# A change to a kernel

A Trainium2 kernel in raw Bass. Each change is traced through the code before it is run; then its result is given, and at the end why.

## The inputs

From the reference program:

~~~python
D_MODEL = 1024
BATCH = 1
SEQ = 256
DEPTH = 2
EPS = 1e-6
ROPE_THETA = 10000.0
MIX_WIDTH = 1024
RET_HEADS = 4
RET_HEAD_DIM = 128
RET_WIDTH = RET_HEADS * RET_HEAD_DIM
RET_CHUNK = 128
HGRN_HEADS = 4
HGRN_DK = 128
HGRN_DV = 128
HGRN_WIDTH = HGRN_HEADS * HGRN_DK
HGRN_CHUNK = 64
AB_IN = 4 * RET_WIDTH + 4 * HGRN_WIDTH
SB_HEADS = 4
SB_HEAD_DIM = 128
SB_WIDTH = SB_HEADS * SB_HEAD_DIM
DIFF_HEADS = 4
DIFF_QK_DIM = 64
DIFF_V_DIM = 128
DIFF_WIDTH = DIFF_HEADS * DIFF_V_DIM
CD_IN = 3 * SB_WIDTH + 3 * DIFF_WIDTH
Q_BLOCK = 128
N_GROUPS = 4
EXPERTS_PER_GROUP = 8
N_EXPERTS = N_GROUPS * EXPERTS_PER_GROUP
TOP_K = 2
EXPERT_FF = 512
ROW_BLOCK = 256
kernel_name = "hybrid_ret_hgrn2_stickbreak_diffattn_hiermoe"
F32 = jnp.float32
~~~

The reference program's inputs, by name, type and shape:

~~~text
x: float32 [1, 256, 1024]
positions: int32 [1, 256]
norm_mix: float32 [2, 1024]
norm_ffn: float32 [2, 1024]
w_in_ab: float32 [1, 1024, 4096]
w_out_ab: float32 [1, 1024, 1024]
ret_gnorm: float32 [1, 4, 128]
hgrn_lb_logits: float32 [3, 512]
hgrn_onorm: float32 [1, 4, 128]
w_in_cd: float32 [1, 1024, 3072]
w_out_cd: float32 [1, 1024, 1024]
diff_qnorm: float32 [1, 64]
diff_knorm: float32 [1, 64]
diff_lam_q1: float32 [1, 64]
diff_lam_k1: float32 [1, 64]
diff_lam_q2: float32 [1, 64]
diff_lam_k2: float32 [1, 64]
diff_subln: float32 [1, 128]
router_group_w: float32 [2, 1024, 4]
router_group_b: float32 [2, 4]
router_expert_w: float32 [2, 1024, 32]
router_expert_b: float32 [2, 32]
w_gate: float32 [2, 32, 1024, 512]
w_up: float32 [2, 32, 1024, 512]
w_down: float32 [2, 32, 512, 1024]
~~~

## The kernel

This version passes the check below. Parts that the changes do not touch are left out, as marked.

~~~python
from contextlib import ExitStack
import math
import numpy as np
import concourse.bass as bass
from concourse import mybir
ALU = mybir.AluOpType
ACT = mybir.ActivationFunctionType
F32 = mybir.dt.float32
I32 = mybir.dt.int32
AX = mybir.AxisListType.X
P = 128
SEQ = 256
D = 1024
LOG_EXP = "natural_log_exp_and_others"
TC = SEQ // P
KC = D // P
HEADS = 4
HD = 128
GROUP_W = HEADS * HD
# ... lines 20 to 23 left out
N_GROUPS = 4
PER_GROUP = 8
N_EXPERTS = N_GROUPS * PER_GROUP
FF = 512
FC = FF // P
TILE = 4
SLOTS = P // TILE
# ... lines 31 to 49 stand in the diff
GROUPS = 6
OVER_BUFFERS = RING // 2
SCRATCH = 1024
BIG = 1e30
LAM_INIT = 0.8 - 0.6 * math.exp(-0.3 * 1)
# ... lines 55 to 60 left out
TRI = 384
# ... lines 62 to 68 left out
ROOTS = ((2, 2), (20, 8), (28, 8), (2, 2), (2, 2), (44, 16), (44, 16), (44, 8), (2, 2))
def shape_constants():
    p = np.arange(P)[:, None]
    f128, f256 = np.arange(P)[None, :], np.arange(SEQ)[None, :]
    parts = {}
    inv = [1.0 / (np.float32(10000.0) ** (np.arange(0, d, 2, dtype=np.float32) / np.float32(d))) for d in (128, 64)]
    parts["gain_cols"] = np.zeros((P, 2 * KC))
# ... lines 76 to 91 stand in the diff
    where, at = {}, 0
    for name, a in parts.items():
        where[name] = (at, at + a.shape[1])
        at += a.shape[1]
    return np.ascontiguousarray(np.concatenate([a.astype(np.float32) for a in parts.values()], 1)), where
# ... lines 97 to 103 left out
def build(nc, t, where, const_width, stop_after=4):
    with ExitStack() as ctx:
        def sb(name, shape, dt=F32):
            return ctx.enter_context(nc.sbuf_tensor(name, shape, dt))
        def sem(name):
            return ctx.enter_context(nc.semaphore(name))
# ... lines 110 to 133 stand in the diff
            a, b = where[name]
            if b <= KEPT_CONSTS:
                return consts[:, a:b]
# ... lines 137 to 143 stand in the diff
        kT = part("mix", 1024, "p (h t) -> p h t", h=HEADS)
        q2T = part("mix", 1024, "p (h t) -> p h t", h=HEADS)
# ... lines 146 to 150 left out
        cumf = part("mix", 1024, "p (h t) -> p h t", h=HEADS)
        tmp = part("mix", 1024)
        st2 = part("mix", HEADS * TRI, "p (h n) -> p h n", h=HEADS)
        by_head = lambda a: a.rearrange("p (h t) -> p h t", h=HEADS)
        h_halves = h[:, :, :, :].rearrange("p a b s -> p a (b s)")
# ... lines 156 to 162 stand in the diff
        h_flat = h[:, :, :, :].rearrange("p a b s -> p (a b s)")
        sta = h_flat[:, 0:HEADS * TRI].rearrange("p (h n) -> p h n", h=HEADS)
        sbe = h_flat[:, HEADS * TRI:(HEADS + 1) * TRI]
        sbz = part("mix1", 2 * TRI, "p (b n) -> p b n", b=2)
        sbl = part("mix1", TRI)
# ... lines 168 to 174 left out
        selw = sb("selw", [P, TC, P])[:, :, :]
        spread = sb("spread", [P, TC, P])[:, :, :]
# ... lines 177 to 183 stand in the diff
        wtab = sb("wtab", [P, TC, N_EXPERTS + TILE])[:, :, :]
        picked = sb("picked", [P, TC, N_EXPERTS])[:, :, :]
        xT = mixed[:, 0, :].rearrange("p (c s) -> p c s", c=KC)
# ... lines 187 to 206 stand in the diff
                 "levels_ready", "scores_done", "st_ready", "pv_done", "sq_out", "out_used",
                 "roped", "turned", "turned_sb", "val_ready", "gate_sig", "gated", "mix_turned", "mixT_ready",
# ... lines 209 to 213 left out
        S = {n: sem(n) for n in names}
        proj_used = [sem(f"proj_used{i}") for i in range(2)]
        unit_landed = [sem(f"unit_landed{i}") for i in range(RING + WIDE)]
        over_landed = {(l, i): sem(f"over{l}_landed{i}") for l in range(2) for i in range(OVER_BUFFERS)}
        MOE_NAMES = ["sel_ready", "gathered", "xT_ready", "sig_ready", "act_ready",
                     "turned", "actT_ready", "y_ready", "y_half", "spread_done", "round_done",
                     "turn", "used", "placed"]
        M = {l: {n: sem(f"moe{l}_{n}") for n in MOE_NAMES} for l in range(2)}
        block = ctx.enter_context(nc.Block())
# ... lines 223 to 230 stand in the diff
            return unit_base(layer) + UNITS_IN[layer] + UNITS_OUT
        def unit_place(layer, n):
# ... lines 233 to 243 left out
        def last_use(layer, place):
            return max(i + 1 for i in range(unit_base(layer), moe_base(layer) + n_moe) if in_turn[i][2] == place)
# ... lines 246 to 252 left out
        def and_wait(eng, instruction, signal, value):
            instruction.then_inc(signal, 1)
            eng.wait_ge(signal, value)
        def proj(g):
            return psum[:, 2 * (g % 2):2 * (g % 2) + 2, :]
        def wait_projected(eng, n):
            eng.wait_ge(S["unit_used"], n if n <= UNITS_IN[0] else unit_base(1) + n - UNITS_IN[0])
        def flat(a):
            return a.rearrange("p a b -> p (a b)")
        def heads(a):
            return a.rearrange("p c (h d) -> p c h d", h=HEADS)
        @block.sync
        def _(sp):
# ... lines 266 to 269 left out
            def load_expert_unit(layer, u):
                quad, matrix, j = u // PER_QUAD, u // TILE % MATRICES, u % TILE
                w, rows = (("w_gate", KC), ("w_up", KC), ("w_down", FC))[matrix]
                if u == n_moe - 1:
                    n = expert_unit(layer, u)
                    sp.wait_ge(S["unit_used"], unit_free(layer, n))
                    for b, signal in enumerate((S["half_landed"], unit_landed[unit_place(layer, n)])):
                        sp.dma_start(slot(layer, n)[:, b * HALF:(b + 1) * HALF],
                                     t["quarters"][layer, 2, j, :, b * HALF:(b + 1) * HALF]).then_inc(signal, 16)
                elif (quad, matrix) in QUARTERED:
                    load_unit(layer, expert_unit(layer, u), lambda s: s, t["quarters"][layer, matrix, j])
                else:
                    src = t[w][layer, quad * TILE + j].rearrange("(p c) n -> p (c n)", c=rows)
                    load_unit(layer, expert_unit(layer, u), lambda s: s, src)
            def group_source(layer, quad, j):
                w, rows = (("w_gate", KC), ("w_up", KC), ("w_down", FC))[j // 2]
                part_ = slice((j % 2) * (rows // 2), (j % 2 + 1) * (rows // 2))
# ... lines 287 to 289 left out
            sp.dma_start(x[:, 0, :], x_in[:, 0, :]).then_inc(S["x_first_landed"], 16)
            sp.dma_start(consts[:, 0:FIRST_CONSTS], t["consts"][:, 0:FIRST_CONSTS]).then_inc(S["first_landed"], 16)
            sp.dma_start(x[:, 1, :], x_in[:, 1, :]).then_inc(S["x_second_landed"], 16)
            def load_in(layer, n):
                load_unit(layer, n, lambda s: s, t["w_in"][layer * UNITS_IN[0] + n])
            for b, signal in enumerate((S["begin_landed"], unit_landed[unit_place(0, 0)])):
# ... lines 296 to 302 stand in the diff
            sp.dma_start(masks0, t["consts"][:, KEPT_CONSTS:LAYER1_CONSTS]).then_inc(S["masks0_landed"], 16)
            for which, name in enumerate(("ret_gnorm", "hgrn_onorm")):
                sp.dma_start(retg[:, which, :], t[name].rearrange("a h d -> a (h d)").broadcast_to([P, GROUP_W])).then_inc(
# ... lines 306 to 333 stand in the diff
                with sp.If(count > SLOTS):
                    sp.wait_ge(S["unit_used"], mb + n_moe)
                    m = M[layer]
                    def over_group(n, quad, j):
                        if not (isinstance(n, int) and n == 0 and j < OVER_BUFFERS):
                            sp.wait_ge(m["used"], n * GROUPS + (j + 1 - OVER_BUFFERS))
                        sp.dma_start(group_buffer(j % OVER_BUFFERS), group_source(layer, quad, j)).then_inc(
# ... lines 341 to 354 left out
            for b in range(2):
                for tc in range(TC):
                    cols = slice(b * 512, (b + 1) * 512)
                    sp.wait_ge(S["finished"], 4 + 2 * b + tc + 1)
                    sp.dma_start(out[:, tc, cols], x[:, tc, cols]).then_inc(S["stored"], 16)
            sp.wait_ge(S["stored"], 16 * 2 * TC)
        ACC, GATE, UP, YB = 0, 4, 5, 6
        def wait_matrices(eng, layer, rnd, i, matrices):
            if isinstance(rnd, int):
                eng.wait_ge(S["unit_used"], i * PER_QUAD + (moe_base(layer) + matrices * TILE))
            else:
                eng.wait_ge(M[layer]["used"], (rnd - 1) * (QUADS * GROUPS) + i * GROUPS + 2 * matrices)
        def keep_busy(pe, times, bank, left, right):
# ... lines 368 to 377 stand in the diff
                               start=False, stop=False, skip_group_check=True)
            return mm
        def moe_pe(pe, layer, over, rnd):
            m = M[layer]
            n17, n16 = rnd * (QUADS + 1), rnd * QUADS
# ... lines 383 to 411 left out
            def matrix(i, matrix, out, inp, rows, width, halfway=lambda: None, quarterway=lambda: None):
# ... lines 413 to 417 left out
                last = (i, matrix) == (QUADS - 1, 2)
                for c in range(rows - per if last else rows):
                    if c == rows // 2:
                        halfway()
                    if c == rows // 4:
# ... lines 423 to 429 stand in the diff
                            if not quartered and c == 0 and n == 0:
                                wait_unit(pe, layer, units[e])
                            slots = slice(e * SLOTS, (e + 1) * SLOTS)
                            unit, at = (units[c // per], (e * per + c % per) * width) if quartered else (units[e], c * width)
# ... lines 434 to 436 left out
                            if not quartered and c == rows - 1 and n == width // 512 - 1:
                                mm.then_inc(S["unit_used"], 1)
                    if quartered and (c + 1) % per == 0:
# ... lines 440 to 446 stand in the diff
            if over:
                gather()
            else:
                gather_chunks(0, 2, YB + 1).then_inc(S["gather_begun"], 1)
# ... lines 451 to 453 left out
            def quad(i, last=False):
                first = not over and i == 0
                if first:
                    pe.wait_ge(S["xT_begun"], layer + 1)
                else:
# ... lines 459 to 467 stand in the diff
                matrix(i, 1, UP, xT, KC, FF)
                pe.wait_ge(m["sel_ready"], n17 + i + 2)
                gather(1 if last else KC // 2)
                pe.wait_ge(m["act_ready"], n16 + i + 1)
# ... lines 472 to 487 left out
            def last_half(n):
                if n == 0:
                    pe.wait_ge(S["half_landed"], 16 * (layer + 1))
                else:
                    wait_unit(pe, layer, expert_unit(layer, n_moe - 1))
                for e in range(TILE):
                    slots = slice(e * SLOTS, (e + 1) * SLOTS)
                    at = n * HALF + e * 512
                    mm = pe.matmul(psum[slots, YB + n, :], actT[:, FC - 1, slots],
                                   slot(layer, expert_unit(layer, n_moe - 1))[:, at:at + 512], start=False, stop=True)
# ... lines 498 to 504 stand in the diff
                last_half(1).then_inc(S["unit_used"], 1)
                with pe.Fori(0, OVER_ROUNDS) as r:
                    moe_pe(pe, layer, 1, r + 1)
                pe.wait_ge(m["y_ready"], 2 * QUADS * OVER_ROUNDS + y_all)
# ... lines 509 to 521 left out
        def moe_act(act, layer, over, rnd):
            m = M[layer]
            n17, n16 = rnd * (QUADS + 1), rnd * QUADS
# ... lines 525 to 534 left out
            def act_quad(i, last=False):
# ... lines 536 to 545 left out
                nc.scalar.copy(y_sb[:, 0:512], psum[:, YB, :]).then_inc(m["y_ready"], 1)
                if last:
                    wait_matrices(act, layer, rnd, i, 3)
                    nc.scalar.copy(y_sb[:, 512:1024], psum[:, YB + 1, :]).then_inc(m["y_ready"], 1)
            keep_gathered(n17 + 1, first=not over)
            with act.Fori(0, QUADS if over else QUADS - 1) as i:
# ... lines 552 to 560 stand in the diff
            STEPS = 1
# ... lines 562 to 583 left out
            def dve_quad(i, last=False):
# ... lines 585 to 596 left out
                if not last:
                    wait_matrices(dve, layer, rnd, i, 3)
                    nc.vector.tensor_copy(y_sb[:, 512:1024], psum[:, YB + 1, :]).then_inc(m["y_ready"], 1)
# ... lines 600 to 603 left out
        def add_experts(dve, layer):
            for n in range(2):
# ... lines 606 to 612 stand in the diff
            roots_asked.append((col, count))
# ... lines 614 to 620 left out
        def take_root(act, turn):
            col, count = ROOTS[len(roots_taken)]
# ... lines 623 to 679 left out
        def by_row(dst, banks):
            return nc.vector.tensor_tensor(dst.rearrange("p (h t) -> p h t", t=SEQ),
                                           flat(banks).rearrange("p (h t) -> p h t", t=SEQ),
                                           inv_row.unsqueeze(1).broadcast_to([P, HEADS, SEQ]), ALU.mult)
# ... lines 684 to 706 left out
        def _(pe):
# ... lines 708 to 776 left out
            def project_out(layer, meanwhile):
                for half in range(2):
# ... lines 779 to 793 left out
                    mm.then_inc(S["unit_used"], 1)
            def route_and_experts(layer):
# ... lines 796 to 804 stand in the diff
                start_sums(pe, layer, (0,))
# ... lines 806 to 813 stand in the diff
                mm = pe.matmul(psum[:, 5, 32:64], ones[:, 0:P], picked[:, 0, :], start=False, stop=True, skip_group_check=True)
# ... lines 815 to 819 left out
            pe.wait_ge(S["filler_ready"], 1)
# ... lines 821 to 834 left out
            def scores_hgrn(hd):
                pe.wait_ge(S["near_ready"], 1)
                bank = next_scores()
                def at(t):
# ... lines 839 to 843 left out
                for width, x_level in reversed(list(zip(LEVELS, levels))):
                    for lo in range(0, SEQ, 2 * width):
                        mid = lo + width
                        cols = at(mid) if width < P else P
# ... lines 848 to 894 left out
            def stick_sums(hd):
                pe.wait_ge(S["stick_l"], hd + 1)
                if hd >= 1:
# ... lines 898 to 906 stand in the diff
                    pe.wait_ge(S["diff_in"], hd)
# ... lines 908 to 929 left out
            def stick_attend():
                pe.wait_ge(S["val_ready"], 4)
                pe.wait_ge(S["stick_a"], HEADS)
                for hd in range(HEADS):
                    cols = slice(hd * HD, (hd + 1) * HD)
                    at = (hd % 2) * SEQ
                    bank = MIX_BANKS[1][1] + hd // 2
                    pe.matmul(psum[:, bank, at:at + SEQ], val[:, 0, cols], sta[:, hd, 0:SEQ], start=True, stop=False,
                              skip_group_check=True)
                    mm = pe.matmul(psum[:, bank, at + P:at + SEQ], val[:, 1, cols], sta[:, hd, SEQ:TRI], start=False, stop=True,
                                   skip_group_check=True)
# ... lines 941 to 965 left out
        def _(act):
# ... lines 967 to 1039 left out
            nc.scalar.activation(tmp, flat(psum[:, 4:6, :]), ACT.Square).then_inc(S["sq_out"], 1)
# ... lines 1041 to 1043 left out
            scaled(flat(qT), 7, ACT.Sigmoid).then_inc(S["gate_sig"], 1)
            finish_mixer(0)
            route(0)
            moe_act(act, 0, 0, 0)
# ... lines 1048 to 1055 stand in the diff
                act.wait_ge(S["turned_sb"], 5)
                nc.scalar.copy(small[0:1, 61:62], small[0:1, 60:61]).then_inc(proj_used[1], 1)
# ... lines 1058 to 1069 left out
            def diff_exp(hd):
                act.wait_ge(S["diff_max"], hd + 1)
                s = dss[:, hd % 2]
                at = 16 * (hd % 2)
# ... lines 1074 to 1079 left out
            def diff_keep(hd):
                act.wait_ge(S["diff_turned"], hd + 1)
                nc.scalar.copy(diff_aT[:, hd, :], psum[:, TURN_BANKS[hd], 0:TRI]).then_inc(S["diff_aT"], 1)
            diff_squares(0)
# ... lines 1084 to 1089 stand in the diff
            diff_exp(1)
            diff_exp(2)
# ... lines 1092 to 1116 left out
        def _(pool):
# ... lines 1118 to 1128 left out
        def _(dve):
            turn = InTurn(dve, S["dve_turn"])
            V = nc.vector
            def finish_mixer(layer):
                dve.wait_ge(S["mix_turned"], 2 * layer + 2)
                keep_mixT(layer, 1, V.tensor_copy).then_inc(S["mixT_ready"], 1)
                for tc in range(TC):
                    if tc == 0:
                        dve.wait_ge(S["out_first"], layer + 1)
                    else:
                        dve.wait_ge(S["unit_used"], moe_base(layer))
                    V.tensor_tensor(x[:, tc, :], x[:, tc, :], flat(psum[:, OUT_BANK[layer] + 2 * tc:OUT_BANK[layer] + 2 * tc + 2, :]),
                                    ALU.add).then_inc(S["added"], 1)
# ... lines 1142 to 1148 stand in the diff
                norm_root(dve, turn, 2 * layer + 1)
            def rope_by_head(src, dst, width, cols, t1, t2):
# ... lines 1151 to 1164 stand in the diff
                inverse_root(dve, V.tensor_scalar(r, r, 1.0 / width, EPS, ALU.mult, ALU.add), turn, col, count)
                return r
# ... lines 1167 to 1273 left out
            turn(V.tensor_tensor(lbw[:, 0, :], lbt[:, 0, :], lb4, ALU.mult))
            turn(V.tensor_scalar(lbw[:, 1, :], lbw[:, 0, :], -1.0, 1.0, ALU.mult, ALU.add))
# ... lines 1276 to 1281 stand in the diff
            wait_projected(dve, 1)
            and_wait(dve, by_row(tmp, proj(0)), S["f_scaled"], 1)
            V.memset(small[:, 4:5], 0.0).then_inc(proj_used[0], 1)
            dve.wait_ge(S["f_sig"], 1)
            for hd in range(HEADS):
                cols = slice(hd * SEQ, (hd + 1) * SEQ)
                V.tensor_scalar(tmp[:, cols], tmp[:, cols], lbw[:, 1, hd:hd + 1], lbw[:, 0, hd:hd + 1], ALU.mult, ALU.add)
                r = V.tensor_scalar(k2T[:, hd, :], cumf[:, hd, :], lbw[:, 1, hd:hd + 1], None, ALU.mult)
            turn(r)
            and_wait(dve, V.tensor_scalar(tmp, tmp, F_FLOOR, None, ALU.max), S["f_ready"], 1)
# ... lines 1292 to 1298 stand in the diff
                            sub[:, :, SUB // 2 - 1].unsqueeze(2).broadcast_to([P, HEADS * NSUB, SUB]),
                            ALU.subtract).then_inc(S["mid_in"], 1)
# ... lines 1301 to 1316 left out
            V.tensor_tensor(flat(near_q), flat(near_q), flat(q2T), ALU.mult).then_inc(S["near_ready"], 1)
# ... lines 1318 to 1321 left out
                r.then_inc(S["levels_ready"], 1)
# ... lines 1323 to 1329 stand in the diff
                dve.wait_ge(S["scores_done"], k + 1)
                V.tensor_tensor(dst, psum[:, 4 + k % 2, 0:TRI], table, ALU.mult).then_inc(S["st_ready"], 1)
            def silu_gate(g, dst):
                dve.wait_ge(S["gate_sig"], g - 5)
                for tc in range(TC):
                    part_ = dst[:, tc * 512:(tc + 1) * 512]
# ... lines 1336 to 1357 left out
            for hd in range(HEADS):
                if hd >= 2:
                    dve.wait_ge(S["pv_done"], hd - 1)
# ... lines 1361 to 1369 stand in the diff
            gated_norm(1, 4, GROUP_W)
# ... lines 1371 to 1374 left out
            moe_dve(dve, 0, 0, 0, gates)
# ... lines 1376 to 1389 stand in the diff
            def stick_in(hd):
# ... lines 1391 to 1404 left out
            def qk_norm_rope(n):
# ... lines 1406 to 1410 left out
                by = lambda a: a.rearrange("p c (h d) -> p c h d", d=64)
                y = tmp1.rearrange("p (c n d) -> p c n d", c=TC, d=64)
                and_wait(dve, V.tensor_tensor(y, by(proj(g)), r.rearrange("p (c n) -> p c n", c=TC).unsqueeze(3)
                                              .broadcast_to([P, TC, 8, 64]), ALU.mult), proj_used[g % 2], 5)
# ... lines 1415 to 1421 stand in the diff
                s = dss[:, hd % 2]
                and_wait(dve, V.scalar_tensor_tensor(s, psum[:, 6:8, 0:TRI], -SCALE_DIFF,
                                                     const("causal_add").unsqueeze(1).broadcast_to([P, 2, TRI]),
                                                     ALU.mult, ALU.subtract), S["diff_in"], hd + 1)
                at = 8 + 16 * (hd % 2)
                V.tensor_reduce(small[:, at:at + 2], s[:, :, 0:P], AX, ALU.min)
                V.tensor_reduce(small[:, at + 2:at + 4], s[:, :, P:TRI], AX, ALU.min).then_inc(S["diff_max"], 1)
            def diff_out(hd):
# ... lines 1430 to 1433 left out
                at = 12 + 16 * (hd % 2)
# ... lines 1435 to 1444 left out
            def diff_norm():
# ... lines 1446 to 1451 left out
                for tc in range(TC):
                    r = V.tensor_tensor(mixed[:, tc, GROUP_W:D].rearrange("p (h d) -> p h d", d=HD),
                                        mixed[:, tc, GROUP_W:D].rearrange("p (h d) -> p h d", d=HD),
# ... lines 1455 to 1461 stand in the diff
            diff_in(0)
# ... lines 1463 to 1487 left out
PARAMS = ["x", "norm_ffn", "ret_gnorm", "hgrn_onorm", "w_gate", "w_up", "w_down"]
def laid_out(inputs):
    put = {n: np.ascontiguousarray(inputs[n]) for n in PARAMS}
    w_in, w_out = [], []
    for layer, pair in enumerate(("ab", "cd")):
# ... lines 1493 to 1495 left out
        for half in OUT_ORDER[layer]:
# ... lines 1497 to 1502 left out
    last = slice(N_EXPERTS - TILE, N_EXPERTS)
    put["quarters"] = np.stack([np.stack([quarters(inputs["w_gate"][l, :TILE], KC), quarters(inputs["w_up"][l, last], KC),
                                          quarters(inputs["w_down"][l, last], FC)]) for l in range(2)])
# ... lines 1506 to 1522 stand in the diff
    import concourse.bacc as bacc
    from concourse.bass_utils import run_bass_kernel_spmd
    nc = bacc.Bacc("TRN2", target_bir_lowering=False, num_devices=1, dynamic_dma_scratch_size=SCRATCH)
    consts, where = shape_constants()
# ... lines 1527 to 1532 stand in the diff
    t["out"] = nc.dram_tensor("out", (1, SEQ, D), F32, kind="ExternalOutput").ap()
# ... lines 1534 to 1536 left out
~~~

## The check

Each version is built for the chip and then run in the instruction-level simulator with its race detector on. The run must end, and the outputs must be finite and agree with the reference within bounds. A version can fail by a data race, a semaphore race, a deadlock, NaN or inf, wrong values, a read of memory that it has not written, or a refusal by the build. The simulator fills memory that was never written with NaN and refuses most reads of bytes that still belong to an earlier tile. The race detector takes semaphore waits and drains, with what follows from them, as order. Queue order serves between TensorE's matmuls and transposes, except in the row-tile case below; on another engine it does not order a compute instruction's write after an earlier compute instruction's read, whatever the distance. It also counts as data races, when nothing orders them, two engines on one PSUM bank and 32-partition quadrant, reads included; two matmuls from different row tiles of one tiling mode into one bank and quadrant; and two Pool instructions in which different Q7 cores both read or both write the same 16 partitions, the cores being counted from each operand's start partition. A wait on an engine's compute instruction covers its earlier compute instructions. Most reads of SBUF or PSUM bytes last written under another tensor's name are refused, padding included.

## Change 1, to the kernel above

~~~diff
--- before.py
+++ after.py
@@ -31,19 +31,19 @@
 QUADS = N_EXPERTS // TILE
 OVER_ROUNDS = SEQ // SLOTS - 1
 FIRST_CONSTS = 2 * KC + P + 96
-KEPT_CONSTS = FIRST_CONSTS + 2 * P + SEQ + 32 + N_EXPERTS
+KEPT_CONSTS = FIRST_CONSTS + 2 * P + 32 + N_EXPERTS + 2 * 36
 N_SMALL = 2
-TABLES = (("lbt", (3, HEADS)), ("dg", (2, 64)), ("dlam", (4, 64)), ("subln", (HD,)), ("gcol", (2, KC)), ("rw", (2, KC, 36)),
-          ("rb", (2, 36)))
+TABLES = ((("lbt", (3, HEADS)), ("gcol", (KC,)), ("rw", (KC, 36))),
+          (("dg", (2, 64)), ("dlam", (4, 64)), ("subln", (HD,)), ("gcol", (KC,)), ("rw", (KC, 36))))
 RING = 6
-WIDE = 5
+WIDE = 6
 UNIT = 4096
 HALF = UNIT // 2
 UNITS_IN = (8, 6)
 UNITS_OUT = 2
-PLACES_IN = ((0, 1, 2, 3, 4, 5, 0, 1), (2, 3, 4, 5, 0, 1))
-PLACES_OUT = (2, 3)
-PLACES_MOE = (4, 5, 0, 1, 6, 7, 8, 9, 2, 3, 10)
+PLACES_IN = ((0, 1, 2, 3, 4, 5, 0, 1), (4, 5, 0, 1, 2, 3))
+PLACES_OUT = ((2, 3), (4, 5))
+PLACES_MOE = ((4, 5, 0, 1, 2, 3, 10, 11, 6, 7, 8, 9), (0, 1, 2, 3, 4, 5, 10, 11, 6, 7, 8, 9))
 MATRICES = 3
 PER_QUAD = MATRICES * TILE
 QUARTERED = ((0, 0), (QUADS - 1, 1), (QUADS - 1, 2))
@@ -76,16 +76,17 @@
     parts["ident"] = (p == f128)
     parts["inv_freq"] = np.broadcast_to(np.concatenate(inv)[None, :], (P, 96))
     parts["before"] = (p < f128)
-    parts["from_on"] = (p >= f128)
-    parts["ones"] = np.ones((P, SEQ))
+    parts["ones"] = np.ones((P, P))
     parts["iota"] = np.broadcast_to(np.arange(1, SLOTS + 1)[None, :], (P, SLOTS))
     parts["falling"] = np.broadcast_to((N_EXPERTS - np.arange(N_EXPERTS))[None, :], (P, N_EXPERTS))
+    parts["router_b"] = np.zeros((P, 2 * 36))
     le = np.concatenate([p <= f256, p <= f128], 1)
     lt = np.concatenate([p < f256, p < f128], 1)
     rel = np.concatenate([f256 - p, f128 - p], 1).astype(np.float64)
     parts["decay"] = np.concatenate(
         [np.where(rel >= 0, (1 - 2.0 ** (-5 - h)) ** np.maximum(rel, 0), 0.0) * SCALE for h in range(HEADS)], 1)
     parts["causal_scale"] = le * SCALE
+    parts["from_on"] = (p >= f128)
     parts["strict_add"] = np.where(lt, 0.0, -BIG)
     low = p >= f128
     parts["causal_add"] = np.where(np.concatenate([low, np.ones((P, P), bool), low], 1), 0.0, -BIG)
@@ -110,24 +111,28 @@
         ring = sb("ring", [P, RING, UNIT])
         wide = sb("wide", [P, WIDE * UNIT])
         consts = sb("consts", [P, KEPT_CONSTS])
-        x = sb("x", [P, TC, D])
         h = sb("h", [P, TC, KC, P])
         mixed = sb("mixed", [P, TC, D])
         small = sb("small", [P, 96])
         pos_i = sb("pos_i", [P, TC], I32)
-        rope = sb("rope", [P, 2, TC, 96])
+        rope_kept = sb("rope_kept", [P, 2, TC, 32])
         psum = ctx.enter_context(nc.psum_tensor("psum", [P, 8, 512], F32))
-        arena_w = (WIDE - 1) * UNIT
+        arena_w = (WIDE - 2) * UNIT
+        BORDERS = {"last": arena_w, "final": arena_w + UNIT, "final0": arena_w + UNIT, "final1": arena_w + UNIT}
         taken = {}
         def part(who, width, shape=None, **dims):
             a = taken.get(who, 0)
             taken[who] = a + width
-            assert taken[who] <= (arena_w, UNIT)[who == "last"], (who, taken)
-            a += arena_w * (who == "last")
+            assert taken[who] <= (UNIT if who in BORDERS else arena_w), (who, taken)
+            a += BORDERS.get(who, 0)
             v = wide[:, a:a + width]
             return v.rearrange(shape, **dims) if shape else v
         hT = part("last", KC * SEQ, "p (c t) -> p c t", c=KC)
         gain = part("last", D)
+        x = part("final", TC * D, "p (c d) -> p c d", c=TC)
+        taken["final0"] = taken["final1"] = taken["final"]
+        rope = part("final0", 2 * TC * 96, "p (a c d) -> p a c d", a=2, c=TC)
+        scan_ones = part("final0", SEQ)
         def flat_pair(a):
             return a.rearrange("p a b -> p (a b)")
         def const(name):
@@ -137,7 +142,8 @@
             tables, start = (masks0, KEPT_CONSTS) if b <= LAYER1_CONSTS else (masks1, LAYER1_CONSTS)
             return tables[:, a - start:b - start]
         gain_cols = const("gain_cols").rearrange("p (l c) -> p l c", l=2)
-        ident, before, from_on = const("ident"), const("before"), const("from_on")
+        rb = const("router_b").rearrange("p (l n) -> p l n", l=2)
+        ident, before = const("ident"), const("before")
         ones = const("ones")
         sin_t, cos_t = rope[:, 0], rope[:, 1]
         qT = part("mix", 1024, "p (h t) -> p h t", h=HEADS)
@@ -156,7 +162,7 @@
         levels = [by_head(h_halves[:, 0, :]), by_head(h_halves[:, 1, :])]
         levels += [part("mix", 1024, "p (h t) -> p h t", h=HEADS) for _ in range(2)]
         near_q = part("last", 1024, "p (h t) -> p h t", h=HEADS)
-        LAYER1_CONSTS = where["strict_add"][0]
+        LAYER1_CONSTS = where["from_on"][0]
         masks0 = part("mix", LAYER1_CONSTS - KEPT_CONSTS)
         retg = part("mix", 2 * GROUP_W, "p (a n) -> p a n", a=2)
         taken["mix1"] = keep_mix
@@ -177,7 +183,7 @@
         sig = sb("sig", [P, FF])[:, :]
         y_sb = sb("y_sb", [P, D])[:, :]
         near_k = by_head(y_sb)
-        rt = sb("rt", [P, 512])[:, :]
+        rt = mixed[:, 1, 0:FF]
         diag = sel
         inv_row = flat_pair(selw)
         rank = sb("rank", [P, TC, N_EXPERTS + TILE])[:, :, :]
@@ -187,20 +193,21 @@
         act_h = mixed[:, 1, 0:FF].rearrange("p (c s) -> p c s", c=FC)
         actT = mixed[:, 1, FF:2 * FF].rearrange("p (c s) -> p c s", c=FC)
         lbw = sb("lbw", [P, 4, HEADS])
-        tables = sb("tables", [P, sum(math.prod(shape) for _, shape in TABLES)])
-        def table(wanted, names="abc"):
+        tables = [part(f"final{l}", sum(math.prod(shape) for _, shape in TABLES[l])) for l in range(2)]
+        def table(l, wanted, names="abc"):
             at = 0
-            for name, shape in TABLES:
+            for name, shape in TABLES[l]:
                 if name == wanted:
-                    v = tables[:, at:at + math.prod(shape)]
+                    v = tables[l][:, at:at + math.prod(shape)]
                     if len(shape) == 1:
                         return v
                     dims = " ".join(names[:len(shape)])
                     return v.rearrange(f"p ({dims}) -> p {dims}", **dict(zip(names, shape)))
                 at += math.prod(shape)
-        lbt, dg, dlam, subln, gcol, rw, rb = (table(name) for name, _ in TABLES)
+        lbt, dg, dlam, subln = table(0, "lbt"), table(1, "dg"), table(1, "dlam"), table(1, "subln")
+        gcol, rw = [[table(l, name) for l in range(2)] for name in ("gcol", "rw")]
         over_i = sb("over_i", [P, 2], I32)
-        names = ["small_landed", "begin_landed", "gather_begun", "xT_begun", "half_landed", "x_first_landed", "x_second_landed", "first_landed", "pos_landed", "lb_landed", "masks0_landed", "masks_landed", "consts_landed", "filler_ready", "gain_landed", "gain_used", "unit_used", "stored",
+        names = ["small_landed", "tables_landed", "sums_started", "begin_landed", "gather_begun", "xT_begun", "half_landed", "x_first_landed", "x_second_landed", "first_landed", "pos_landed", "lb_landed", "masks0_landed", "masks_landed", "consts_landed", "filler_ready", "gain_landed", "gain_used", "unit_used", "stored",
                  "act_turn", "dve_turn", "rope_args", "rope_ready", "pos_ready",
                  "squares", "normed", "x_start_turned", "hT_first", "hT_second", "hT_third", "diag_ready", "row_done", "f_scaled", "q_scaled", "lb_in", "lb_exp",
                  "f_sig", "f_ready", "f_log", "cum_ready", "q_sig", "mid_in", "mid_exp", "level_in", "level_exp", "near_ready",
@@ -223,8 +230,8 @@
         n_moe = QUADS * PER_QUAD
         in_turn = []
         for l in range(2):
-            in_turn += [(l, n, p) for n, p in enumerate(PLACES_IN[l] + PLACES_OUT)]
-            in_turn += [(l, UNITS_IN[l] + UNITS_OUT + u, PLACES_MOE[u % len(PLACES_MOE)]) for u in range(n_moe)]
+            in_turn += [(l, n, p) for n, p in enumerate(PLACES_IN[l] + PLACES_OUT[l])]
+            in_turn += [(l, UNITS_IN[l] + UNITS_OUT + u, PLACES_MOE[l][u % (RING + WIDE)]) for u in range(n_moe)]
         def unit_base(layer):
             return layer * (UNITS_IN[0] + UNITS_OUT + n_moe)
         def moe_base(layer):
@@ -296,7 +303,7 @@
                 sp.dma_start(slot(0, 0)[:, b * HALF:(b + 1) * HALF], t["w_in"][0, :, b * HALF:(b + 1) * HALF]).then_inc(signal, 16)
             sp.dma_start(pos_i[:, :], t["positions"]).then_inc(S["pos_landed"], 16)
             sp.dma_start(consts[:, FIRST_CONSTS:], t["consts"][:, FIRST_CONSTS:KEPT_CONSTS]).then_inc(S["consts_landed"], 16)
-            sp.dma_start(tables[:, :], t["tables"]).then_inc(S["lb_landed"], 16)
+            sp.dma_start(tables[0], t["tables0"]).then_inc(S["lb_landed"], 16)
             load_in(0, 1)
             load_in(0, 2)
             load_in(0, 3)
@@ -306,28 +313,36 @@
                     S["small_landed"], 16)
             for layer in range(2):
                 base = unit_base(layer)
-                for n in range(4 if layer == 0 else 0, UNITS_IN[layer]):
+                if layer == 1:
+                    for n in range(4):
+                        load_in(layer, n)
+                    sp.wait_ge(S["unit_used"], last_use(0, RING + WIDE - 1))
+                    sp.dma_start(tables[1], t["tables1"]).then_inc(S["tables_landed"], 16)
+                    sp.wait_ge(S["gain_used"], 1)
+                    sp.wait_ge(S["unit_used"], last_use(0, RING + WIDE - 2))
+                sp.dma_start(gain[:, :], t["norm_ffn"][layer:layer + 1, :].broadcast_to([P, D])).then_inc(S["gain_landed"], 16)
+                for n in range(4, UNITS_IN[layer]):
                     load_in(layer, n)
                 if layer == 1:
                     sp.wait_ge(S["finished"], 2 * TC)
                     sp.dma_start(masks1, t["consts"][:, LAYER1_CONSTS:]).then_inc(S["masks_landed"], 16)
-                if layer == 1:
-                    sp.wait_ge(S["gain_used"], 1)
-                    sp.wait_ge(S["unit_used"], last_use(0, RING + WIDE - 1))
-                sp.dma_start(gain[:, :], t["norm_ffn"][layer:layer + 1, :].broadcast_to([P, D])).then_inc(S["gain_landed"], 16)
                 for n in range(UNITS_OUT):
                     load_unit(layer, UNITS_IN[layer] + n, lambda s: s, t["w_out"][layer * UNITS_OUT + n])
                 mb = moe_base(layer)
-                for u in range(4):
+                for u in range(TILE):
                     load_expert_unit(layer, u)
                 sp.wait_ge(S["gated"], 2 + layer)
                 if layer == 1:
                     sp.wait_ge(S["mix_turned"], 4)
-                for u in range(4, 10):
+                for u in (8, 9, 10, 11, 4, 5):
                     load_expert_unit(layer, u)
                 sp.wait_ge(S["logits_done"], layer + 1)
                 sp.wait_ge(S["normed"], TC * (layer + 1))
-                for u in range(10, n_moe):
+                load_expert_unit(layer, 6)
+                sp.wait_ge(S["sums_started"], layer + 1)
+                sp.wait_ge(S["squares"], TC * (2 * layer + 2))
+                load_expert_unit(layer, 7)
+                for u in range(RING + WIDE, n_moe):
                     load_expert_unit(layer, u)
                 sp.wait_ge(S["route_ready"], layer + 1)
                 count = sp.value_load(over_i[0:1, layer:layer + 1], min_val=0, max_val=SEQ)
@@ -368,10 +383,10 @@
             for _ in range(times):
                 pe.matmul(psum[:, bank, 0:SEQ], left, right, start=True, stop=True, skip_group_check=True)
         def start_sums(pe, layer, banks):
-            pe.wait_ge(M[layer]["y_ready"], 2)
             for b in banks:
-                pe.matmul(psum[:, ACC + b, :], spread[:, 0, :], y_sb[:, 0:512], start=True, stop=False,
-                          skip_group_check=True)
+                mm = pe.matmul(psum[:, ACC + b, :], ident, x[:, b // 2, (b % 2) * 512:(b % 2 + 1) * 512], start=True, stop=False,
+                               skip_group_check=True)
+            return mm
         def spread_back(pe, tc, halves=(0, 1)):
             for n in halves:
                 mm = pe.matmul(psum[:, ACC + 2 * tc + n, :], spread[:, tc, :], y_sb[:, 512 * n:512 * (n + 1)],
@@ -423,7 +438,7 @@
                         quarterway()
                     if quartered and c % per == 0:
                         if last and c > 0:
-                            keep_busy(pe, 3, UP, ident, ones)
+                            keep_busy(pe, 3, UP, ident, consts[:, 0:SEQ])
                         wait_unit(pe, layer, units[c // per])
                     for n in range(width // 512):
                         for e in range(TILE):
@@ -440,7 +455,7 @@
                         mm.then_inc(S["unit_used"], 1)
             pe.wait_ge(m["sel_ready"], n17 + 1)
             if over:
-                pe.wait_ge(m["y_ready"], 2 * (n16 + 1))
+                pe.wait_ge(m["y_ready"], 2 * n16)
             else:
                 pe.wait_ge(S["normed"], TC * (layer + 1))
             count = None
@@ -459,9 +474,10 @@
                     pe.wait_ge(m["xT_ready"], (n17 + i) * 2 + 1)
                 matrix(i, 0, GATE, xT, KC, FF, halfway=lambda: pe.wait_ge(m["xT_ready"], (n17 + i) * 2 + 2),
                        quarterway=gather_rest if first else lambda: None)
-                pe.wait_ge(m["y_ready"], 2 * (n16 + i + 1))
-                for tc in range(TC):
-                    spread_back(pe, tc)
+                if not first:
+                    pe.wait_ge(m["y_ready"], 2 * (n16 + i))
+                    for tc in range(TC):
+                        spread_back(pe, tc)
                 if not last:
                     up_and_down(i)
             def up_and_down(i, last=False):
@@ -498,7 +514,7 @@
                 return mm
             def spread_half(n, tc):
                 spread_back(pe, tc, (n,)).then_inc(m["spread_done"], 1)
-            y_all = 2 * (QUADS + 1)
+            y_all = 2 * QUADS
             with pe.If(count > SLOTS):
                 up_and_down(QUADS - 1, last=True)
                 last_half(0).then_inc(m["y_half"], 1)
@@ -552,9 +568,6 @@
                 act_quad(i)
             if not over:
                 act_quad(QUADS - 1, last=True)
-        def clear_outputs(layer):
-            nc.vector.memset(y_sb, 0.0).then_inc(M[layer]["y_ready"], 1)
-            nc.vector.memset(flat(spread), 0.0).then_inc(M[layer]["y_ready"], 1)
         def moe_dve(dve, layer, over, rnd, after_one_hots=None):
             m = M[layer]
             n17, n16 = rnd * (QUADS + 1), rnd * QUADS
@@ -606,7 +619,7 @@
                 for tc in range(TC):
                     part_ = x[:, tc, 512 * n:512 * (n + 1)]
                     dve.wait_ge(M[layer]["spread_done"], 2 * n + tc + 1)
-                    nc.vector.tensor_tensor(part_, part_, psum[:, ACC + 2 * tc + n, :], ALU.add).then_inc(S["finished"], 1)
+                    nc.vector.tensor_copy(part_, psum[:, ACC + 2 * tc + n, :]).then_inc(S["finished"], 1)
         roots_asked, roots_taken = [], []
         def inverse_root(dve, instruction, turn, col, count):
             assert ROOTS[len(roots_asked)] == (col, count)
@@ -796,9 +809,9 @@
                 def logits(tc):
                     for c in range(KC):
                         mm = pe.matmul(psum[:, 4, tc * 36:(tc + 1) * 36], hT[:, c, tc * P:(tc + 1) * P],
-                                       rw[:, layer, c, :], start=c == 0, stop=c == KC - 1)
+                                       rw[layer][:, c, :], start=c == 0, stop=c == KC - 1)
                     return mm
-                pe.wait_ge(S["router_ready"], 2)
+                pe.wait_ge(S["router_ready"], layer + 1)
                 pe.wait_ge(S["xT_first"], layer + 1)
                 logits(0)
                 turn_x(pe, layer, 1)
@@ -806,8 +819,8 @@
                 pe.wait_ge(S["xT_second"], layer + 1)
                 pe.wait_ge(S["xT_third"], layer + 1)
                 logits(1).then_inc(S["logits_done"], 1)
-                start_sums(pe, layer, (1, 2, 3))
-                keep_busy(pe, 5, 7, ident, ones)
+                start_sums(pe, layer, (1, 2, 3)).then_inc(S["sums_started"], 1)
+                keep_busy(pe, 5, 7, ident, consts[:, 0:SEQ])
                 pe.wait_ge(S["picked_ready"], layer + 1)
                 both = picked.rearrange("p c e -> p (c e)")
                 pe.matmul(psum[:, 5, 0:64], before, both, start=True, stop=False, skip_group_check=True)
@@ -898,9 +911,9 @@
                     pe.wait_ge(S["stick_arg"], hd)
                 else:
                     pe.wait_ge(S["diff_aT"], 2)
-                pe.matmul(psum[:, 5, 0:SEQ], from_on, sbl[:, 0:SEQ], start=True, stop=False, skip_group_check=True)
+                pe.matmul(psum[:, 5, 0:SEQ], const("from_on"), sbl[:, 0:SEQ], start=True, stop=False, skip_group_check=True)
                 pe.matmul(psum[:, 5, P:SEQ], ones[:, 0:P], sbl[:, SEQ:TRI], start=False, stop=True, skip_group_check=True)
-                mm = pe.matmul(psum[:, 5, SEQ:TRI], from_on, sbl[:, SEQ:TRI], start=True, stop=True, skip_group_check=True)
+                mm = pe.matmul(psum[:, 5, SEQ:TRI], const("from_on"), sbl[:, SEQ:TRI], start=True, stop=True, skip_group_check=True)
                 mm.then_inc(S["stick_r"], 1)
             def diff_scores(hd):
                 if hd >= 1:
@@ -1048,8 +1061,6 @@
             take_over_rounds(0)
             nc.scalar.preload_act_table_set(LOG_EXP)
             begin_act(act, turn, 1)
-            act.wait_ge(S["lam_dot"], 1)
-            nc.scalar.activation(small[:, 40:42], small[:, 40:42], ACT.Exp).then_inc(S["lam_exp"], 1)
             def keep_keys():
                 wait_projected(act, 12)
                 nc.scalar.copy(flat(kT), flat(proj(11))).then_inc(S["turned_sb"], 1)
@@ -1084,6 +1095,8 @@
             take_root(act, turn)
             diff_squares(1)
             keep_turned(q2T, 3)
+            act.wait_ge(S["lam_dot"], 1)
+            nc.scalar.activation(small[:, 40:42], small[:, 40:42], ACT.Exp).then_inc(S["lam_exp"], 1)
             take_root(act, turn)
             keep_turned(k2T, 4)
             diff_exp(0)
@@ -1142,7 +1155,6 @@
                     if tc == 0:
                         V.memset(wtab.rearrange("p c e -> p (c e)"), 0.0)
                         V.memset(rank.rearrange("p c e -> p (c e)"), 0.0)
-                        clear_outputs(layer)
                 dve.wait_ge(S["added"], 2 * layer + 2)
                 dve.wait_ge(S["x_turned"], TC * layer + 2)
                 keep_xT(layer, 1, slice(1, 2), V.tensor_copy).then_inc(S["xT_third"], 1)
@@ -1151,14 +1163,16 @@
                 half = width // 2
                 n = GROUP_W // width
                 x1, x2 = src[:, :, :, 0:half], src[:, :, :, half:width]
-                for_all = lambda tab: tab[:, :, cols].unsqueeze(2).broadcast_to([P, TC, n, half])
-                c, s = for_all(cos_t), for_all(sin_t)
+                for_all = lambda tab: tab.unsqueeze(2).broadcast_to([P, TC, n, half])
+                c, s = for_all(cols[:, 1]), for_all(cols[:, 0])
                 turn(V.tensor_tensor(t1, x1, c, ALU.mult))
                 turn(V.tensor_tensor(t2, x2, s, ALU.mult))
                 turn(V.tensor_tensor(dst[:, :, :, 0:half], t1, t2, ALU.subtract))
                 turn(V.tensor_tensor(t1, x2, c, ALU.mult))
                 turn(V.tensor_tensor(t2, x1, s, ALU.mult))
                 return V.tensor_tensor(dst[:, :, :, half:width], t1, t2, ALU.add)
+            def gain_router(l):
+                V.tensor_tensor(rw[l], rw[l], gcol[l].unsqueeze(2).broadcast_to([P, KC, 36]), ALU.mult).then_inc(S["router_ready"], 1)
             def inverse_rms(squares, col, count, width):
                 r = small[:, col:col + count]
                 turn(V.tensor_reduce(r, squares, AX, ALU.add))
@@ -1276,6 +1290,8 @@
             dve.wait_ge(S["rope_ready"], 1)
             turn(V.tensor_tensor(cos_t, cos_t, cos_t, ALU.mult))
             turn(V.tensor_scalar(cos_t, cos_t, -2.0, 1.0, ALU.mult, ALU.add))
+            turn(V.memset(scan_ones, 1.0))
+            turn(V.tensor_copy(rope_kept[:, :, :, :], rope[:, :, :, 64:96]))
             by_ret = rope[:, :, :, 0:64]
             turn(V.tensor_tensor(by_ret, by_ret, small[:, 2:4].unsqueeze(1).unsqueeze(3).broadcast_to([P, 2, TC, 64]), ALU.mult))
             keep_row(dve, turn, 0)
@@ -1292,7 +1308,7 @@
             dve.wait_ge(S["f_log"], 1)
             dve.wait_ge(S["consts_landed"], 16)
             for hd in range(HEADS):
-                r = V.tensor_tensor_scan(cumf[:, hd, :], ones, tmp[:, hd * SEQ:(hd + 1) * SEQ], 0.0, ALU.mult, ALU.add)
+                r = V.tensor_tensor_scan(cumf[:, hd, :], scan_ones, tmp[:, hd * SEQ:(hd + 1) * SEQ], 0.0, ALU.mult, ALU.add)
             and_wait(dve, r, S["cum_ready"], 1)
             sub = flat(cumf).rearrange("p (i s) -> p i s", s=SUB)
             V.tensor_tensor(tmp.rearrange("p (i s) -> p i s", s=SUB), sub,
@@ -1323,7 +1339,7 @@
             def rope_ret(g, col):
                 wait_projected(dve, g + 1)
                 t12 = tmp.rearrange("p (a c h d) -> p a c h d", a=2, c=TC, h=HEADS)
-                and_wait(dve, rope_by_head(heads(proj(g)), heads(mixed[:, :, col:col + GROUP_W]), HD, slice(0, 64),
+                and_wait(dve, rope_by_head(heads(proj(g)), heads(mixed[:, :, col:col + GROUP_W]), HD, rope[:, :, :, 0:64],
                                            t12[:, 0], t12[:, 1]), S["roped"], g - 1)
                 V.memset(small[:, 4:5], 0.0).then_inc(proj_used[g % 2], 1)
             def mask(k, dst, table):
@@ -1361,9 +1377,7 @@
                 mask(3 + hd, st[:, hd % 2, :], decay(hd))
             mask(7, st2[:, 3, :], const("causal_scale"))
             dve.wait_ge(S["small_landed"], 16 * N_SMALL)
-            for l in range(2):
-                V.tensor_tensor(rw[:, l], rw[:, l], gcol[:, l, :].unsqueeze(2).broadcast_to([P, KC, 36]),
-                                ALU.mult).then_inc(S["router_ready"], 1)
+            gain_router(0)
             gated_norm(0, 6, 0)
             silu_gate(6, flat(kT))
             gate_it(0, kT, 0)
@@ -1376,14 +1390,7 @@
             take_over_rounds(0)
             add_experts(dve, 0)
             begin_dve(dve, turn, 1)
-            for i in range(2):
-                turn(V.tensor_tensor(dlam[:, 2 * i, :], dlam[:, 2 * i, :], dlam[:, 2 * i + 1, :], ALU.mult))
-                r = V.tensor_reduce(small[:, 40 + i:41 + i], dlam[:, 2 * i, :], AX, ALU.add)
-            and_wait(dve, r, S["lam_dot"], 1)
-            dve.wait_ge(S["lam_exp"], 1)
             neg_lam = small[:, 42:43]
-            turn(V.tensor_tensor(neg_lam, small[:, 41:42], small[:, 40:41], ALU.subtract))
-            turn(V.tensor_scalar(neg_lam, neg_lam, -LAM_INIT, None, ALU.add))
             key_scale = small[:, 38:40]
             turn(V.tensor_scalar(key_scale, small[:, 2:4], SCALE, None, ALU.mult))
             keep_row(dve, turn, 1)
@@ -1415,7 +1422,7 @@
                 turn(V.tensor_tensor(tmp1.rearrange("p (n d) -> p n d", d=64), tmp1.rearrange("p (n d) -> p n d", d=64),
                                      dg[:, n, :].unsqueeze(1).broadcast_to([P, 16, 64]), ALU.mult))
                 t12 = tmp2.rearrange("p (a c h d) -> p a c h d", a=2, c=TC, d=32)
-                and_wait(dve, rope_by_head(y, by(mixed[:, :, n * GROUP_W:(n + 1) * GROUP_W]), 64, slice(64, 96),
+                and_wait(dve, rope_by_head(y, by(mixed[:, :, n * GROUP_W:(n + 1) * GROUP_W]), 64, rope_kept,
                                            t12[:, 0], t12[:, 1]), S["roped"], 3 + n)
             def diff_in(hd):
                 dve.wait_ge(S["scores_done"], 8 + hd + 1)
@@ -1455,7 +1462,16 @@
                                         subln[:, :].unsqueeze(1).broadcast_to([P, HEADS, HD]), ALU.mult)
                 r.then_inc(S["gated"], 1)
             qk_norm_rope(0)
+            dve.wait_ge(S["tables_landed"], 16)
+            for i in range(2):
+                turn(V.tensor_tensor(dlam[:, 2 * i, :], dlam[:, 2 * i, :], dlam[:, 2 * i + 1, :], ALU.mult))
+                r = V.tensor_reduce(small[:, 40 + i:41 + i], dlam[:, 2 * i, :], AX, ALU.add)
+            r.then_inc(S["lam_dot"], 1)
+            gain_router(1)
             qk_norm_rope(1)
+            dve.wait_ge(S["lam_exp"], 1)
+            turn(V.tensor_tensor(neg_lam, small[:, 41:42], small[:, 40:41], ALU.subtract))
+            turn(V.tensor_scalar(neg_lam, neg_lam, -LAM_INIT, None, ALU.add))
             wait_projected(dve, 11)
             and_wait(dve, by_row(flat(qT), proj(10)), proj_used[0], 6)
             dve.wait_ge(S["masks_landed"], 16)
@@ -1506,17 +1522,17 @@
     final = put["quarters"][:, 2, 3].reshape(2, P, TILE, 2, 512)
     put["quarters"][:, 2, 3] = final.transpose(0, 1, 3, 2, 4).reshape(2, P, UNIT)
     every = lambda a: np.broadcast_to(a.reshape(1, -1), (P, a.size))
-    by_row = lambda a: a.reshape(2, KC, P, -1).transpose(2, 0, 1, 3).reshape(P, -1)
-    tables = {
-        "lbt": inputs["hgrn_lb_logits"].reshape(3, HEADS, P).transpose(2, 0, 1).reshape(P, -1),
-        "dg": np.concatenate([every(inputs["diff_qnorm"]), every(inputs["diff_knorm"])], 1),
-        "dlam": np.concatenate([every(inputs["diff_lam_" + n]) for n in ("q1", "k1", "q2", "k2")], 1),
-        "subln": every(inputs["diff_subln"]),
-        "gcol": by_row(inputs["norm_ffn"]),
-        "rw": by_row(np.concatenate([inputs["router_group_w"], inputs["router_expert_w"]], 2)),
-        "rb": every(np.concatenate([inputs["router_group_b"], inputs["router_expert_b"]], 1)),
-    }
-    put["tables"] = np.concatenate([tables[name] for name, _ in TABLES], 1)
+    by_row = lambda a: a.reshape(KC, P, -1).transpose(1, 0, 2).reshape(P, -1)
+    for l in range(2):
+        tables = {
+            "lbt": inputs["hgrn_lb_logits"].reshape(3, HEADS, P).transpose(2, 0, 1).reshape(P, -1),
+            "dg": np.concatenate([every(inputs["diff_qnorm"]), every(inputs["diff_knorm"])], 1),
+            "dlam": np.concatenate([every(inputs["diff_lam_" + n]) for n in ("q1", "k1", "q2", "k2")], 1),
+            "subln": every(inputs["diff_subln"]),
+            "gcol": by_row(inputs["norm_ffn"][l]),
+            "rw": by_row(np.concatenate([inputs["router_group_w"][l], inputs["router_expert_w"][l]], 1)),
+        }
+        put[f"tables{l}"] = np.concatenate([tables[name] for name, _ in TABLES[l]], 1)
     put["positions"] = inputs["positions"].reshape(TC, P).T
     return {f"in_{n}": np.ascontiguousarray(a) for n, a in put.items()}
 def kernel(**inputs):
@@ -1527,6 +1543,8 @@
     arrays = laid_out(inputs)
     a, b = where["gain_cols"]
     consts[:, a:b] = inputs["norm_mix"].reshape(2, KC, P).transpose(2, 0, 1).reshape(P, 2 * KC)
+    a, b = where["router_b"]
+    consts[:, a:b] = np.concatenate([inputs["router_group_b"], inputs["router_expert_b"]], 1).reshape(1, -1)
     arrays["in_consts"] = consts
     t = {n[3:]: nc.dram_tensor(n, a.shape, mybir.dt.from_np(a.dtype), kind="ExternalInput").ap()
          for n, a in arrays.items()}
~~~

### Trace

1. Hunks, in order.
- Constants and places: `WIDE` goes 5 to 6. `PLACES_OUT` and `PLACES_MOE` become per layer and `TABLES` splits in two. `KEPT_CONSTS` is recomputed.
- `shape_constants`: `ones` narrows to 128, `router_b` is new, and `from_on` moves behind `causal_scale`.
- Allocation: `x`, `rope`, `scan_ones` and both tables move into the last unit of `wide`. `rope_kept` is new.
- `rb` and `from_on` views change, and so does the start of `LAYER1_CONSTS`.
- `rt` becomes `mixed[:, 1, 0:FF]`.
- `tables` becomes two views. `tables_landed` and `sums_started` are new semaphores.
- `in_turn` takes per-layer places.
- SP queue: `tables0`, `tables1`, gain and units 4 to 11 are reordered, with new waits.
- `start_sums` uses `ident` and `x`. The `keep_busy` operand changes.
- `y_ready` counts drop by 2, and `clear_outputs` goes.
- `add_experts` copies from PSUM.
- `from_on` operands in `stick_sums`. The `lam_exp` activation moves.
- Rope views, `gain_router`, the scan operand, and lambda work moved behind `qk_norm_rope(0)`.
- Host tables and biases.

2. Space in `wide`. `arena_w` = (6-2)*4096 = 16384, as (5-1)*4096 was. "last" starts at 16384 and "final" at 20480. `x` takes 2048. "final0" adds 384 + 256 + (12+8+288) = 948, reaching 2996. "final1" adds 128+256+128+8+288 = 808, reaching 2856. Both are below 4096. `masks1` grows by 128 in `mix1`, but its allocation is left out, so that total cannot be formed.

3. Constants. After the first 240 columns come 128+128+32+32+72 = 392, and `KEPT_CONSTS` = 240+256+32+32+72 = 632. These agree. `consts[:, 0:SEQ]` runs 16 columns beyond the first DMA, yet its two users stand in routing and MoE, after DVE's `dve.wait_ge(S["consts_landed"], 16)` has fed the chain. The data are finite.

4. Can weights overwrite `x` too early? Place 11 is the "final" unit. Layer 0 gives it u = 7, 19, ..., 91. Unit 7 is loaded after `logits_done` >= 1, `normed` >= 2, `sums_started` >= 1 and `squares` >= 4. For layer 1 the values are 2, 4, 2 and 8. The printed sum reads of `x` precede `sums_started`, whose increment sits on the last of the three remaining seeds. `rw[0]` is consumed before `logits_done`. The reads of `rope` and `scan_ones` come earlier still. This overwrite is ordered.

5. Does the seeded sum have the right value? Bank b receives `ident` times `x[:, b // 2, (b % 2) * 512:...]`, so banks 0 to 3 hold (tc, half) = (0,0), (0,1), (1,0), (1,1). `add_experts` reads `ACC + 2 * tc + n`, the same mapping. Copying instead of adding therefore counts the residual once. Unit 91, an up matrix of quad 7, is used before `spread_done`, so DVE's write to `x` follows it.

6. The removed `y_ready` wait. Would seed 0 now collide with DVE's read of the projection banks? It follows `turn_x(pe, layer, 1)`, whose body is left out, though that transpose needs the added `x`. The printed lines show no break.

7. Counts without the two clears. Quad i waits 2*(n16+i): quad 1 waits 2, quad 7 waits 14, and overflow round 1 begins at 16. Quad 0 of round 0 has no old output and skips `spread_back`. `y_all` = 16 matches eight quads of two increments. No missing increment appears.

8. Places in layer 1. Inputs use 4,5,0,1,2,3, outputs 4,5, and experts begin 0,1,2,3,4,5. Each reuse follows in unit order. SP first issues inputs 0 to 3, then waits for unit 91 of layer 0, issues `tables1`, waits for unit 90 and issues gain. PE can finish layer 0 without those loads, so no cycle shows here.

9. Rope views. `by_ret` and `rope_kept` both have the sin/cos pair on axis 1. `cols[:, 1]` is cosine and `cols[:, 0]` sine. `rope_kept` is [P, 2, TC, 32], and `for_all` yields [P, TC, 8, 32] for width 64. The copy comes before the scale on columns 0:64. Shapes and values agree.

10. `rt` shares bytes with `act_h`. Routing comes after `dve.wait_ge(S["mix_turned"], 2 * layer + 2)`, which shows TensorE's transposes of `mixed` done. The lines where `gates` reads `rt` are left out, so this alias stays open and no finding rests on it.

11. Who writes `dg` before its first read? It now lies in `tables[1]`, at "final1", and is filled only by `sp.dma_start(tables[1], t["tables1"]).then_inc(S["tables_landed"], 16)`. The readers are on DVE. Inside `qk_norm_rope(n)` stands `dg[:, n, :].unsqueeze(1).broadcast_to([P, 16, 64])`, an operand of the multiply into `tmp1`. The call order at the end is:
`qk_norm_rope(0)`
`dve.wait_ge(S["tables_landed"], 16)`
Call 0 thus reads `dg[:, 0, :]`, 64 columns of the DMA's destination, before the only wait on `tables_landed`. That semaphore is new, so the unchanged left-out lines cannot wait on it.

12. Could another wait cover this DMA? Call 0 needs projection 8. That follows from `wait_projected(dve, 11)` for projection 10, two calls later, and makes it unit 0 of layer 1. SP issues `load_in(1, 0)` before `tables1`, so its landing says nothing about the later table. Gain is issued after `tables1`, but no printed DVE line waits for `gain_landed` before call 0; the Trainium skill's page "DMA: Bandwidth & Descriptors" says that only the full semaphore count shows that the data landed. `masks_landed` is awaited later still. `finished` comes from DVE and, before call 0, bears only on the layer 0 side. `lam_dot` and the `router_ready` of `gain_router(1)` are signalled after the read. Nothing orders the DMA write with DVE's read.

13. The other table readers on DVE: the `dlam` products, `gain_router(1)`, `qk_norm_rope(1)` and `subln` all follow the `tables_landed` wait. `lam_dot` comes before ACT's Exp, and DVE waits for `lam_exp` after `qk_norm_rope(1)`. ACT's Exp stands after `keep_turned(q2T, 3)`, whose data need only `qk_norm_rope(0)`, so no cycle appears.

14. Weighing. The unordered pair is the `tables1` DMA write against DVE's read of `dg[:, 0, :]`. It exists on every schedule, even when the DMA happens to land early and the values come out right. The bytes already carry weights under the name `wide`, so an unwritten read is less likely to be the first report. Stale gains would give wrong values, but the detector should name the race first. The `rt` alias and the `masks1` space are only possible faults. The forecast is a data race on the layer 1 table region of `wide`.

Verdict before the run: it fails with a data race (chance of passing: 4 in 100).

### Result

The version failed with a data race.

~~~text
RaceCondition: Single-core race (core 0)
READ(wide) without proper synchronization with prior op WRITE(wide) that updates tables_landed to 16, but this READ only waited on tables_landed >= 0. The prior op is SDMA packets on HWDGE queue of SP (qSPDynamicHW) engines 0,1,2,3,4,5,6,7,8,9,10,11,12,13,14,15 (#122 on engine 0).
Prior Instruction I-397 :  SP DMACopy wait:S[unit_used]>=102 out=[dt.float32@wide_set+22528:[[24576, 128], [1, 808]]] in=[dt.float32@in_tables1_set:[[808, 128], [1, 808]]] queue=qSPDynamicHW mode=Copy oob_is_err=True cce_op=AluOpType.bypass single_packet=False ant_dge_precooked=True  update:S[tables_landed]+=16
Current Instruction I-5534 : DVE TensorTensor wait:S[proj_used0]>=5 out=[dt.float32@wide_set+10368:[[24576, 128], [1, 1024]]] in=[dt.float32@wide_set+10368:[[24576, 128], [1, 1024]], dt.float32@wide_set+22528:[[24576, 128], [0, 16], [1, 64]]] op=AluOpType.mult  update:S[dve_turn]++1
~~~

## Trying a fix

Steps 11 and 12 found this fault. The prior write I-397 is the `tables1` DMA into `wide` at 22528 = 20480 + 2048, the start of `dg`. The current read I-5534 is call 0's multiply by `dg[:, 0, :]`, which holds `tables_landed` >= 0 only. The full count of 16 must be awaited before `qk_norm_rope(0)`.

~~~diff
--- before.py
+++ after.py
@@ -1462,6 +1462,6 @@
                                         subln[:, :].unsqueeze(1).broadcast_to([P, HEADS, HD]), ALU.mult)
                 r.then_inc(S["gated"], 1)
+            dve.wait_ge(S["tables_landed"], 16)
             qk_norm_rope(0)
-            dve.wait_ge(S["tables_landed"], 16)
             for i in range(2):
                 turn(V.tensor_tensor(dlam[:, 2 * i, :], dlam[:, 2 * i, :], dlam[:, 2 * i + 1, :], ALU.mult))
~~~

DVE now waits for all 16 increments before any read of `dg`, `dlam`, `subln` or the second router table, so the reported pair is ordered. The earlier wait should close no cycle: SP needs `unit_used` >= 102 for `tables1`, and that use precedes layer 0's `spread_done` and `add_experts`. No count or space changes. The risk left is a second fault behind this one, in the `rt` alias or the moved places. Chance of passing: 82 in 100.

The patched version passed the check.

The run confirms that the wait moved ahead of `qk_norm_rope(0)` removes the race and that the new order does not deadlock; the patched version was not run on a chip. The patch cures the fault. It also orders the work of call 0 that stands before the `dg` multiply behind the `tables1` DMA, which a wait directly before that multiply would not do. The moved places and the `rt` alias were not tested alone.

## Why change 1 failed

Before the change `dg` lay in its own `tables` tensor, filled once by the early DMA that raises `lb_landed`. The wait on that semaphore is in left-out lines.

The rule comes from "DMA: Bandwidth & Descriptors": only the full 16 means that the data landed. On a chip nothing prevents DVE from reading old weight bytes as gains if the DMA is late. Wrong values there are possible, not run.

The trace in hindsight. Steps 11 and 12 decided it and hold: step 11 listed the call before the wait, and step 12 excluded other orderings. The recount also gives 632 kept constants, 2996 and 2856 columns, and `y_ready` waits of 2, 14 and 16.

Steps 6, 10 and 13 lean on left-out lines: the body of `turn_x`, the readers of `rt`, and what `keep_turned(q2T, 3)` waits for. The patched version keeps the `rt` alias, the `masks1` growth and the removed `y_ready` wait, so its pass settles those doubts for this check, though not for a chip.

To carry over. When a table moves from a tensor loaded once at the start into a region reloaded later under a new semaphore, find every reader, including those inside helper functions, and check that the first read, on whatever engine, is ordered after a wait for the full 16. That wait may stand before the call or inside the helper.
